# A change to a kernel

A Trainium2 kernel in Tile for eight cores. Each change is traced through the code before it is run; then its result is given, and at the end why.

## The inputs

From the reference program:

~~~python
D_MODEL = 1024
BATCH = 1
SEQ = 512
DEPTH = 2
GRID_W = 64
CTX_LEN = 256
HEAD_DIM = 64
BLOCK = 128
EPS = 1e-6
ROPE_THETA = 10000.0
NEG_INF = -1e30
A_HEADS = 4
A_KV_HEADS = 2
WINDOW = 128
B_HEADS = 4
B_Q_RANK = 192
B_KV_RANK = 128
B_NOPE = 64
B_ROPE = 32
B_V = 64
C_HEADS = 4
C_QK = 32
C_V = 64
D_HEADS = 4
D_KV_HEADS = 2
N_EXPERTS = 16
CAPACITY_FACTOR = 2
D_EXPERT = 1024
A_COLS = A_HEADS * HEAD_DIM + 2 * A_KV_HEADS * HEAD_DIM
B_COLS = B_Q_RANK + B_KV_RANK + B_ROPE
C_COLS = 4 * C_HEADS * C_QK + C_HEADS * C_V
D_COLS = D_HEADS * HEAD_DIM + 2 * D_KV_HEADS * HEAD_DIM
IN_COLS = A_COLS + B_COLS + C_COLS + D_COLS
COL_SPLITS = (A_COLS, A_COLS + B_COLS, A_COLS + B_COLS + C_COLS)
MIX_WIDTH = A_HEADS * HEAD_DIM + B_HEADS * B_V + C_HEADS * C_V + D_HEADS * HEAD_DIM
kernel_name = "hybrid_parallel_heads_diffusion_block"
_drawn_inputs = setup_float32
def setup_float32(seed: int = 0) -> dict:
    key = jax.random.key(0)
    ks = jax.random.split(key, 24)
    D, L = D_MODEL, DEPTH
    def nrm(i, shape, s):
        return jax.random.normal(ks[i], shape, jnp.float32) * s
    def gain(i, shape):
        return 1.0 + nrm(i, shape, 0.02)
    return {
        "x": nrm(0, (BATCH, SEQ, D), 1.0),
        "c": nrm(1, (BATCH, D), 1.0),
        "ctx": nrm(2, (BATCH, CTX_LEN, D), 1.0),
        "c_ctx": nrm(3, (D,), 1.0),
        "w_mod": nrm(4, (L, D, 6 * D), 0.5 * D ** -0.5),
        "b_mod": nrm(5, (L, 6 * D), 0.02),
        "g_attn": gain(6, (L, D)),
        "g_ffn": gain(7, (L, D)),
        "w_in": nrm(8, (L, D, IN_COLS), D ** -0.5),
        "a_sink": nrm(9, (L, A_HEADS), 0.5),
        "b_q_norm": gain(10, (L, B_Q_RANK)),
        "b_w_uq": nrm(11, (L, B_Q_RANK, B_HEADS * (B_NOPE + B_ROPE)), B_Q_RANK ** -0.5),
        "b_kv_norm": gain(12, (L, B_KV_RANK)),
        "b_w_ukv": nrm(13, (L, B_KV_RANK, B_HEADS * (B_NOPE + B_V)), B_KV_RANK ** -0.5),
        "c_lambda": nrm(14, (L, 4, C_QK), 0.1),
        "c_subln": gain(15, (L, C_V)),
        "d_q_norm": gain(16, (L, HEAD_DIM)),
        "d_k_norm": gain(17, (L, HEAD_DIM)),
        "w_out": nrm(18, (L, MIX_WIDTH, D), MIX_WIDTH ** -0.5),
        "w_router": nrm(19, (L, D, N_EXPERTS), D ** -0.5),
        "w_gate": nrm(20, (L, N_EXPERTS, D, D_EXPERT), D ** -0.5),
        "w_up": nrm(21, (L, N_EXPERTS, D, D_EXPERT), D ** -0.5),
        "w_down": nrm(22, (L, N_EXPERTS, D_EXPERT, D), D_EXPERT ** -0.5),
        "g_final": gain(23, (D,)),
    }
def setup_float32(seed=0):
    import zlib
    import numpy as np
    out = dict(_drawn_inputs(seed))
    spreads = {}
    factors = {'g_attn': 8.0,
     'g_ffn': 5.832,
     'a_sink': 8.0,
     'b_q_norm': 8.0,
     'b_w_uq': 2.691,
     'b_kv_norm': 8.0,
     'c_lambda': 2.997,
     'c_subln': 8.0,
     'd_q_norm': 8.0,
     'd_k_norm': 8.0,
     'g_final': 2.905}
    for name, (base, spread) in spreads.items():
        noise = np.random.default_rng([zlib.crc32(name.encode()), seed]).standard_normal(out[name].shape)
        drawn = base * np.exp(spread * noise) if base else spread * noise
        out[name] = __import__('jax').numpy.asarray(drawn.astype(out[name].dtype))
    for name, factor in factors.items():
        out[name] = (out[name] * factor).astype(out[name].dtype)
    return out
def setup_inputs():
    return {k: jnp.asarray(v).astype(jnp.bfloat16) for k, v in setup_float32(0).items()}
~~~

## The kernel

This version passes the check below. Parts that the changes do not touch are left out, as marked.

~~~python
import math
import ml_dtypes
import numpy as np
import concourse.bass as bass
from concourse import mybir
C8 = ("core_a", "core_b", "hbm")
G8 = [list(range(8))]
BF, F16, F32 = mybir.dt.bfloat16, mybir.dt.float16, mybir.dt.float32
ALU, ACTF, AX = mybir.AluOpType, mybir.ActivationFunctionType, mybir.AxisListType
P, D, T, NLAT, NCTX = 128, 1024, 96, 64, 32
EPS = 1e-6
DEPTH = 2
CHUNKS_COL = (0, 1, 3, 4)
NKB = 13
NVH = 12
VW = 129
def input_shard_spec():
    return {
        "x": (None, C8, None),
        "ctx": (None, C8, None),
        "c": (None, C8),
        "c_ctx": (C8,),
        "w_mod": (None, C8, None),
        "w_gate": (None, C8, None, None),
        "w_up": (None, C8, None, None),
        "w_down": (None, C8, None, None),
    }
# ... lines 28 to 43 left out
def window_masks():
    ms = np.zeros((8, P, 8, 16, 4), np.float32)
    for r in range(8):
        q = r * 64 + np.arange(64)
        k = np.arange(512)
        bad = np.abs(k[None, :] - q[:, None]) > 128
        m = np.where(bad, -1e30, 0.0)
        mk = m.reshape(64, 8, 4, 16).transpose(0, 1, 3, 2)
        ms[r, :64], ms[r, 64:] = mk, mk
    return ms.astype(ml_dtypes.bfloat16)
def kernel(tc, ins, outs):
    nc = tc.nc
    V, S, PE, PL, SY = nc.vector, nc.scalar, nc.tensor, nc.gpsimd, nc.sync
    def bc(ap, shape, *axes):
        for a in axes:
            ap = ap.unsqueeze(a)
        return ap.to_broadcast(shape)
# ... lines 61 to 70 left out
    sel_d = nc.inline_tensor(sel_np, name="sel")
    iota_np = np.tile(np.arange(64, dtype=np.float32)[None] - 1000.0, (P, 1))
    iota_d = nc.inline_tensor(iota_np, name="iotam")
    def pool(name, bufs=1, **kw):
        return tc.tile_pool(name=name, bufs=bufs, **kw)
    with pool("const") as cst, pool("wslot", 5) as wsl, pool("wfix") as wfx, pool("small", 2) as sm:
        psum = {}
        class Banks:
            def __init__(self, name, pairs, singles, proj=0):
                self.cm = pool(name, space=bass.MemoryType.PSUM)
                self.n = (pairs, singles, proj)
            def __enter__(self):
                psum["p"], psum["n"] = self.cm.__enter__(), self.n
            def __exit__(self, *a):
                self.cm.__exit__(*a)
        def big():
            return psum["p"].tile([P, 1024], F32, name="big", tag="big", bufs=psum["n"][0])
        def one(shape=None, dt=F32):
            return psum["p"].tile(shape or [P, 512], dt, name="one", tag="one", bufs=psum["n"][1])
        def pjt():
            return psum["p"].tile([P, 512], F32, name="pj", tag="pj", bufs=psum["n"][2])
        def gate(dst, ev):
            PL.tensor_copy(dst, ev)
        pid = SY.partition_id()
        ccb = cst.tile([P, 2], BF, name="ccb")
        SY.dma_start(out=ccb[:, 0:1], in_=ins["c"][:, :].rearrange("a p -> p a"))
        SY.dma_start(out=ccb[:, 1:2], in_=ins["c_ctx"][:].unsqueeze(1))
        wm = [wsl.tile([P, 8192], BF, name="wslot") for _ in range(2)]
        xin = wm[0][0:T, 6144:7168]
        SY.dma_start(out=xin[0:64, :], in_=ins["x"][0])
        SY.dma_start(out=xin[64:96, :], in_=ins["ctx"][0])
        SY.dma_start(out=wm[0][:, 0:2048], in_=ins["w_mod"][0, :, 0:2048])
        c16 = cst.tile([P, 3 * P], BF, name="c16")
        SY.dma_start(out=c16[:], in_=cst16_d[:, :])
        identb, trib, onesb = c16[:, 0:P], c16[:, P:2 * P], c16[:, 2 * P:3 * P]
        id32 = cst.tile([P, P], F32, name="id32")
        SY.dma_start(out=id32[:], in_=id32_d[:, :])
        rows = cst.tile([P, P], BF, name="rows")
        SY.dma_start(out=rows[0:16, :], in_=ins["g_attn"][:, :].rearrange("l (a b) -> (l a) b", b=P))
        SY.dma_start(out=rows[16:32, :], in_=ins["g_ffn"][:, :].rearrange("l (a b) -> (l a) b", b=P))
        SY.dma_start(out=rows[32:128, :], in_=ins["b_mod"][:, :].rearrange("l (a b) -> (l a) b", b=P))
        rows2 = cst.tile([8, P], BF, name="rows2")
        def win_src(l):
            return ins["w_in"][l].rearrange("(k p) c -> p k c", p=P)
        def load_bd(l):
            wbc = wfx.tile([P, 8, 1120], BF, name="wbc")
            return [wbc, None]
        def load_ad():
            return wsl.tile([P, 8, 1024], BF, name="wslot")
        def dma_b(w, l):
            SY.dma_start(out=w[0][:, :, 0:352], in_=win_src(l)[:, :, 512:864])
        def dma_d(w, l):
            SY.dma_start(out=w[1][:, :, 512:1024], in_=win_src(l)[:, :, 1632:2144])
        def dma_a(w, l):
            SY.dma_start(out=w[1][:, :, 0:512], in_=win_src(l)[:, :, 0:512])
        def dma_c(w, l):
            SY.dma_start(out=w[0][:, :, 352:864], in_=win_src(l)[:, :, 864:1376])
            SY.dma_start(out=w[0][:, :, 864:1120], in_=win_src(l)[:, :, 1376:1632])
        def load_b(l):
            uq = wfx.tile([P, 2, 384], BF, name="uq")
            SY.dma_start(out=uq[:, 0, :], in_=ins["b_w_uq"][l, 0:128])
            SY.dma_start(out=uq[0:64, 1, :], in_=ins["b_w_uq"][l, 128:192])
            ukv = wfx.tile([P, 512], BF, name="ukv")
            SY.dma_start(out=ukv[:], in_=ins["b_w_ukv"][l])
            return uq, ukv
        def load_wout(l, ev=None):
            w = wfx.tile([P, 8, D], BF, name="wout")
            s = ins["w_out"][l].rearrange("(k p) c -> p k c", p=P)
            if ev is not None:
                gate(w[:, 0:8:2, 0:1], bc(ev, [P, 4, 1], 1))
            for q in range(4):
                SY.dma_start(out=w[:, 2 * q:2 * q + 2, :], in_=s[:, 2 * q:2 * q + 2, :])
            return w
        def load_exp(l, i, ev=None):
            e, nm = divmod(i, 3)
            w = wsl.tile([P, 8, D], BF, name="wslot")
            s = ins[("w_gate", "w_up", "w_down")[nm]][l, e].rearrange("(k p) c -> p k c", p=P)
            if ev is not None:
                gate(w[:, 0:8:2, 0:1], bc(ev, [P, 4, 1], 1))
            for q in range(4):
                SY.dma_start(out=w[:, 2 * q:2 * q + 2, :], in_=s[:, 2 * q:2 * q + 2, :])
            return w
        rope = cst.tile([T, 96], F32, name="rope")
        SY.dma_start(out=rope[:], in_=rope_d[bass.ds(pid * T, T), :])
        bn_b = cst.tile([T, 2, 320], BF, name="bn_b")
        SY.dma_start(out=bn_b[:, :, 0:192], in_=ins["b_q_norm"][:, :].partition_broadcast(T))
        SY.dma_start(out=bn_b[:, :, 192:320], in_=ins["b_kv_norm"][:, :].partition_broadcast(T))
        win = load_bd(0)
        win[1] = load_ad()
        dma_b(win, 0)
        wb = load_b(0)
        dma_d(win, 0)
        dn_b = cst.tile([T, 2, 2, 64], BF, name="dn_b")
        SY.dma_start(out=dn_b[:, 0], in_=ins["d_q_norm"][:, :].partition_broadcast(T))
        SY.dma_start(out=dn_b[:, 1], in_=ins["d_k_norm"][:, :].partition_broadcast(T))
        cos64, sin64, cos32, sin32 = rope[:, 0:32], rope[:, 32:64], rope[:, 64:80], rope[:, 80:96]
        ones32 = cst.tile([P, P], F32, name="ones32")
        V.memset(ones32[:], 1.0)
        mhalf = cst.tile([P, 8], F32, name="mhalf")
        V.memset(mhalf[:], -0.5)
        NS = (64, 32)
        qA = [cst.tile([P, 2, 4, n], F16, name="qA%d" % n) for n in NS]
        qD = [cst.tile([P, 2, 4, n], F16, name="qD%d" % n) for n in NS]
        qB = [cst.tile([P, 2, 4, n], F16, name="qB%d" % n) for n in NS]
        qC = [cst.tile([P, 2, 4, 2, n], F16, name="qC%d" % n) for n in NS]
        qR = [cst.tile([T, 4, n], F16, name="qR%d" % n) for n in NS]
        for q in qC:
            PL.memset(q[:], 0.0)
        cols = cst.tile([P, P], F32, name="cols")
        mods = cst.tile([P, 2, 48, 2], F32, name="mods")
        xT = cst.tile([P, 8, T], F32, name="xT")
        cc4 = cst.tile([P, 4], BF, name="cc4")
        ident16 = cst.tile([P, P], F16, name="ident16")
        dn, sub = dn_b, cst.tile([T, 2, 64], F32, name="sub")
        neglam = cst.tile([T, 2], F32, name="neglam")
        wr = cst.tile([P, 2, 8, 16], F32, name="wr")
        wrm = cst.tile([P, 2, 8, 2, 16], F32, name="wrm")
        rbias = cst.tile([T, 2, 16], F32, name="rbias")
        snk = cst.tile([P, 2, 3], F32, name="snk")
        nsnk = cst.tile([P, 2, 3], F32, name="nsnk")
        maskS = cst.tile([P, 512], BF, name="maskS")
        iotam = cst.tile([P, 64], F32, name="iotam")
        cols2 = cst.tile([P, 8], F32, name="cols2")
        lam_init = [0.8 - 0.6 * math.exp(-0.3 * l) for l in range(2)]
        def mod_mm(dst, jobs):
            pt = one()
            for n, (w, c0) in enumerate(jobs):
                PE.matmul(pt[:, 4 * n:4 * n + 4], lhsT=w[:, c0:c0 + 128], rhs=cc4[:], start=True, stop=True)
            V.tensor_reduce(dst, pt[:, 0:4 * len(jobs)].rearrange("p (n h c) -> p n c h", h=2, c=2), AX.X, ALU.add)
        def gains(l, which):
            sc = mods[:, l, 8 + 24 * which:16 + 24 * which, :]
            g = cols[:, 16 * which + 8 * l:16 * which + 8 * l + 8]
            V.scalar_tensor_tensor(sc, sc, 1.0, bc(g, [P, 8, 2], 2), ALU.add, ALU.mult)
        def allgather_mod(dst, mine):
            with tc.collective(replica_groups=G8, shared_outs=[dst[:]], sems=1) as cc:
                inc = cc.remote_dma_broadcast_einops(dst[:], mine[:].rearrange("p a b -> p (a b)"), remote_sem=cc.sems[0], repeat="R p f -> S p R f")
                cc.wait_inc(cc.sems[0], inc, acquire=[dst[:]])
        def late_small(pj):
            rb = wm[1][:, 6144:6400].rearrange("p (l k e) -> p l k e", l=2, k=8)
            SY.dma_start(out=rb, in_=ins["w_router"][:, :, :].rearrange("l (k p) e -> p l k e", p=P))
            PL.tensor_copy(wr[:], rb)
            SY.dma_start(out=rows2[:], in_=ins["g_final"][:].rearrange("(a b) -> a b", b=P))
            SY.dma_start(out=maskS[:], in_=ms_d[bass.ds(pid * P, P), :])
            SY.dma_start(out=iotam[:], in_=iota_d[:, :])
            sub_b = wm[1][0:T, 6656:6784].rearrange("p (a b) -> p a b", a=2)
            lam_b = wm[1][0:T, 6400:6656].rearrange("p (a b c) -> p a b c", a=2, b=4)
            snk_b = wm[1][:, 6784:6792]
            SY.dma_start(out=snk_b, in_=ins["a_sink"][:, :].rearrange("a b -> (a b)").partition_broadcast(P))
            SY.dma_start(out=sub_b, in_=ins["c_subln"][:, :].partition_broadcast(T))
            SY.dma_start(out=lam_b, in_=ins["c_lambda"][:, :, :].partition_broadcast(T))
            lt = pj.tile([T, 2, 2, 32], F32, name="lt", tag="bd", bufs=2)
            lv = lam_b.rearrange("p l (a b) c -> p l a b c", b=2)
            PL.tensor_tensor(lt[:], lv[:, :, :, 0, :], lv[:, :, :, 1, :], ALU.mult)
            ls = cst.tile([T, 2, 2], F32, name="ls")
            V.tensor_reduce(ls[:], lt[:], AX.X, ALU.add)
            S.activation(ls[:], ls[:], ACTF.Exp)
            PL.tensor_tensor(neglam[:], ls[:, :, 1], ls[:, :, 0], ALU.subtract)
            for l in range(2):
                PL.tensor_scalar(neglam[:, l:l + 1], neglam[:, l:l + 1], -lam_init[l], 1.0, ALU.add, ALU.mult)
                PL.tensor_scalar(sub[:, l], sub_b[:, l], 1.0 - lam_init[l], 1.0, ALU.mult, ALU.mult)
            sv = snk_b.rearrange("p (l k j) -> p l k j", l=2, k=2)
            for j in range(2):
                PL.tensor_copy(snk[64 * j:64 * j + 64, :, 0:2], sv[64 * j:64 * j + 64, :, :, j])
            for kv in range(2):
                for j in range(2):
                    p0 = 64 * kv + 32 * j
                    PL.tensor_copy(snk[p0:p0 + 32, :, 2:3], sv[p0:p0 + 32, :, kv, j:j + 1])
            PL.tensor_scalar(nsnk[:], snk[:], -8.0, 1.0, ALU.mult, ALU.mult)
        def rsqrt_(t, v, scale, bias):
            u = sm.tile([t.shape[0], t.free_size()], F32, name="rsu%d" % t.free_size(), bufs=2)
            V.tensor_scalar(u[:], v, scale, bias, ALU.mult, ALU.add)
            PL.tensor_tensor(t, u[:], mhalf[0:t.shape[0], 0:t.free_size()], ALU.pow)
        rcn = cst.tile([T, 1], F32, name="rcn")
        class Norm:
            def __init__(self, w, actp, **kw):
                self.w = w
                self.sq = actp.tile([P, 8, T], F32, name="sq", **kw)
                self.pt = one()
            def chunk(self, d0, n):
                sq = self.sq[:, d0:d0 + n, 0:self.w]
                S.activation(sq, xT[:, d0:d0 + n, 0:self.w], ACTF.Square)
                if n == 2:
                    V.tensor_tensor(sq[:, 0], sq[:, 0], sq[:, 1], ALU.add)
                else:
                    V.tensor_tensor(sq[:, 0:2], sq[:, 0:2], sq[:, 2:4], ALU.add)
                    V.tensor_tensor(sq[:, 0], sq[:, 0], sq[:, 1], ALU.add)
                PE.matmul(self.pt[0:self.w, 0:1], lhsT=sq[:, 0], rhs=ones32[:, 0:1], start=(d0 == 0), stop=(d0 + n == 8))
            def done(self):
                rsqrt_(rcn[0:self.w], self.pt[0:self.w, 0:1], 1.0 / D, EPS)
        def residual(po, l, g0, d0, n, w, actp):
            pv_ = po[:, 0:128 * n].rearrange("p (n c) -> p n c", c=128)
            for sg in range(2 if w == T else 1):
                a, b = ((0, 64), (64, 96))[sg]
                tmp = actp.tile([P, n, b - a], F32, name="tmp%d" % sg, bufs=1)
                V.tensor_tensor(tmp[:], pv_[:, :, a:b], bc(mods[:, l, g0 + d0:g0 + d0 + n, sg], [P, n, b - a], 2), ALU.mult)
                (PL if sg else V).tensor_tensor(xT[:, d0:d0 + n, a:b], xT[:, d0:d0 + n, a:b], tmp[:], ALU.add)
        def split(hi, lo, src):
            S.copy(hi, src)
            V.tensor_tensor(lo, src, hi, ALU.subtract)
        scale = {"A": 0.125, "D": 0.125, "B": 96.0 ** -0.5, "C": 32.0 ** -0.5}
        KB = {"B": (0, 0), "D": (0, 5), "A": (1, 0), "C": (1, 2)}
        VB = {"B": (0, 0), "D": (0, 4), "A": (1, 0), "C": (1, 2)}
        NK = (7, 6)
        for l in range(DEPTH):
# ... lines 275 to 279 left out
            with pool("attn%d" % l) as at:
                hq = at.tile([P, 2, 8, T], F16, name="hq")
                hh, hl = hq[:, 0], hq[:, 1]
                xs = hq[0:T].rearrange("p a b c -> p (a b c)")[:, 0:D]
                lg = at.tile([T, 16], F32, name="lg")
                banks = Banks("psq%d" % l, 0, 4, 4)
                banks.__enter__()
                with pool("norm%d" % l) as nm_:
                    if l == 0:
                        ccs = nm_.tile([P, 2], F32, name="ccs")
                        S.activation(ccs[:], ccb[:], ACTF.Exp, scale=-1.0)
                        V.tensor_scalar(ccs[:], ccs[:], 1.0, None, ALU.add)
                        V.reciprocal(ccs[:], ccs[:])
                        V.tensor_tensor(ccs[:], ccs[:], ccb[:], ALU.mult)
                        V.tensor_copy(cc4[:, 0:2], ccs[:])
                        V.tensor_tensor(cc4[:, 2:4], ccs[:], cc4[:, 0:2], ALU.subtract)
                        mp0 = nm_.tile([P, 16, 2], F32, name="mp0")
                        ma0 = nm_.tile([P, 8, 32], F32, name="ma0")
                        mod_mm(mp0[:], [(wm[0], 128 * j) for j in range(16)])
                        allgather_mod(ma0, mp0)
                        pt = one([P, P], BF)
                        PE.transpose(pt[:], rows[:], identb)
                        V.tensor_copy(cols[:], pt[:])
                        PL.memset(rows[:], 0.0)
                        V.tensor_copy(ident16[:], identb)
                        pt = one([P, 8, T], BF)
                        for k in range(8):
                            PE.transpose(pt[:, k, :], xin[:, 128 * k:128 * k + 128], identb[0:T, 0:T])
                        V.tensor_copy(xT[:, 0:4], pt[:, 0:4])
                        S.copy(xT[:, 4:8], pt[:, 4:8])
                    if l == 0:
                        sqr = nm_.tile([T, D], F32, name="sqr")
                        rc0 = nm_.tile([T, 1], F32, name="rc0")
                        S.activation(sqr[:], xin, ACTF.Square, accum_out=rc0[:])
                        rsqrt_(rcn[:], rc0[:], 1.0 / D, EPS)
                    dgn = nm_.tile([T, T], F32, name="dgn")
# ... lines 316 to 332 left out
                    xg_ = nm_.tile([P, 8, T], F32, name="xg_")
                    h32 = nm_.tile([P, 8, T], F32, name="h32")
# ... lines 335 to 342 left out
                with pool("kv%d" % l) as kvt:
                    kT = [kvt.tile([P, NK[x], 8, T], F16, name="kT%d" % x) for x in range(2)]
                    vg = [kvt.tile([P, 6, 6 * VW], F16, name="vg%d" % x) for x in range(2)]
                    ksend1 = kvt.tile([P, NK[1], T], F16, name="ksend1")
                    vsend1 = kvt.tile([T, 6, VW], F16, name="vsend1")
                    with pool("proj%d" % l) as pj:
                        def proj(dst, wt, c0, n):
                            i = 0
                            for hx in (hh, hl):
                                for k in range(8):
                                    PE.matmul(dst, lhsT=hx[:, k, :], rhs=wt[:, k, c0:c0 + n], start=(i == 0), stop=(i == 15))
                                    i += 1
                        ksend = [pj.tile([P, NK[0], T], F16, name="ksend0"), ksend1]
                        vsend = [pj.tile([T, 6, VW], F16, name="vsend0"), vsend1]
# ... lines 357 to 359 left out
                        def vput(kind, src, n):
                            x, h0 = VB[kind]
                            S.copy(vsend[x][:, h0:h0 + n, 0:64], src)
                            V.tensor_tensor(vsend[x][:, h0:h0 + n, 65:129], src, vsend[x][:, h0:h0 + n, 0:64], ALU.subtract)
                        def do_rope(dst1, dst2, src, cos, sin, H, half):
                            t1 = pj.tile([T, 512], F32, name="rt1", tag="rt1", bufs=2)
                            t2 = pj.tile([T, 512], F32, name="rt2", tag="rt2", bufs=1)
                            a = t1[:, 0:H * 2 * half].rearrange("p (h s d) -> p h s d", h=H, s=2)
                            b = t2[:, 0:H * 2 * half].rearrange("p (h s d) -> p h s d", h=H, s=2)
                            V.tensor_tensor(a, src, bc(cos, [T, H, 2, half], 1, 1), ALU.mult)
                            V.tensor_tensor(b, src, bc(sin, [T, H, 2, half], 1, 1), ALU.mult)
                            PL.tensor_tensor(dst1, a[:, :, 0], b[:, :, 1], ALU.subtract)
                            PL.tensor_tensor(dst2, b[:, :, 0], a[:, :, 1], ALU.add)
                        def place(kind, qf, kf, qt, d):
                            nq, nk = qf.shape[1], kf.shape[1]
                            x, kb = KB[kind]
                            krow = pj.tile([T, nk, 2, d], F16, name="krow%d" % (nk * d), bufs=2 if nk == 2 else 1)
                            S.copy(krow[:, :, 0], kf)
                            V.tensor_tensor(krow[:, :, 1], kf, krow[:, :, 0], ALU.subtract)
                            qrow = pj.tile([T, 2, nq, 2, d], F16, name="qrow", tag="qrow", bufs=2)
                            qd = bc(qf, [T, nq, 2, d], 2)
                            S.copy(qrow[:, 0], qd)
                            V.tensor_tensor(qrow[:, 1], qd, qrow[:, 0], ALU.subtract)
                            nb = nk * 2 * d // 128
                            kr_ = krow[:].rearrange("p a b c -> p (a b c)")
                            qr_ = qrow[:].rearrange("p s a b c -> p (s a b c)")
                            pk = one([P, nb, T], F16)
                            for i in range(nb):
                                PE.transpose(pk[:, i], kr_[:, 128 * i:128 * i + 128], ident16[0:T, 0:T])
                            S.copy(ksend[x][:, kb:kb + nb].rearrange("p a (i t) -> p a t i", t=6), pk[:].rearrange("p a (t i) -> p a t i", t=6))
                            pq = one([P, 2, 4, T], F16)
                            for i in range(8):
                                PE.transpose(pq[:, i // 4, i % 4], qr_[:, 128 * i:128 * i + 128], ident16[0:T, 0:T])
                            for sg in range(ns):
                                a, b = ((0, 64), (64, 96))[sg]
                                eng = (S.copy, V.tensor_copy)[sg] if not last else V.tensor_copy
                                if kind == "C":
                                    for ab in range(2):
                                        r = slice(64 * ab, 64 * ab + 64)
                                        eng = V.tensor_copy if ab else S.copy
                                        for hl_ in range(2):
                                            eng(qt[sg][r, hl_, :, ab, :], pq[r, hl_, :, a:b])
                                else:
                                    eng(qt[sg][:], pq[:, :, :, a:b])
                        def exchange(x):
                            with tc.collective(replica_groups=G8, shared_outs=[kT[x][:], vg[x][:]], sems=2) as cc:
                                i1 = cc.remote_dma_broadcast_einops(kT[x][:], ksend[x][:], remote_sem=cc.sems[0], repeat="R p a c -> S p a R c")
                                i2 = cc.remote_dma_broadcast_einops(vg[x][:], vsend[x][:].rearrange("p h d -> p (h d)"), remote_sem=cc.sems[1],
                                                                    repeat="R (t i) c -> S (R i) t c", sizes={"t": 6, "i": 16})
                                cc.wait_inc(cc.sems[0], i1, acquire=[kT[x][:]])
                                cc.wait_inc(cc.sems[1], i2, acquire=[vg[x][:]])
                        pB = pjt()
                        proj(pB[0:T, 0:352], wbc, 0, 352)
                        junk = pj.tile([T, 384], F32, name="junk", tag="bd", bufs=2)
                        bl = pj.tile([T, 384], F32, name="bl", tag="bd", bufs=2)
                        bs = pj.tile([T, 2], F32, name="bs")
# ... lines 416 to 420 left out
                        lr = pj.tile([T, 2, 320], F16, name="lr")
# ... lines 422 to 426 left out
                        lT = pj.tile([P, 2, 3, T], F16, name="lT")
                        S.copy(lT[:, :, 0::2], pt[:, :, 0::2, 0:T])
                        V.tensor_copy(lT[0:64, :, 1], pt[0:64, :, 1, 0:T])
                        kr = pj.tile([T, 32], F32, name="kr")
# ... lines 431 to 443 left out
                        qr = pj.tile([T, 4, 2, 16], F32, name="qr")
                        do_rope(qr[:, :, 0], qr[:, :, 1], pqv[:, :, 64:96].rearrange("p h (s d) -> p h s d", s=2), cos32, sin32, 4, 16)
                        place("B", pqv[:, :, 0:64], pkvv[:, :, 0], qB, 64)
                        rst = pj.tile([T, 5, 3, 32], F16, name="rst")
# ... lines 448 to 463 left out
                        dsq = pj.tile([T, 6, 64], F32, name="dsq", tag="bd", bufs=2)
                        pDv = pD[0:T, 0:384].rearrange("p (h d) -> p h d", d=64)
                        S.activation(dsq[:], pDv, ACTF.Square)
                        ds_ = pj.tile([T, 6], F32, name="ds_")
                        V.tensor_reduce(ds_[:], dsq[:], AX.X, ALU.add)
                        rsqrt_(ds_[:], ds_[:], 1.0 / 64, EPS)
                        dnr = pj.tile([T, 6, 64], F32, name="dnr", tag="bd", bufs=2)
                        V.tensor_tensor(dnr[:], pDv, bc(ds_[:], [T, 6, 64], 2), ALU.mult)
                        PL.tensor_tensor(dnr[:, 0:4], dnr[:, 0:4], bc(dn[:, 0, l, :], [T, 4, 64], 1), ALU.mult)
                        PL.tensor_tensor(dnr[:, 4:6], dnr[:, 4:6], bc(dn[:, 1, l, :], [T, 2, 64], 1), ALU.mult)
                        vput("D", pD[0:T, 384:512].rearrange("p (h d) -> p h d", d=64), 2)
                        def qk64(kind, src, qt):
                            ro = pj.tile([T, 6, 2, 32], F32, name="ro", tag="rrow", bufs=1)
                            do_rope(ro[:, :, 0], ro[:, :, 1], src, cos64, sin64, 6, 32)
                            rv_ = ro[:].rearrange("p h s d -> p h (s d)")
                            place(kind, rv_[:, 0:4], rv_[:, 4:6], qt, 64)
                        qk64("D", dnr[:].rearrange("p h (s d) -> p h s d", s=2), qD)
                        exchange(0)
                        pA = pjt()
# ... lines 483 to 489 left out
                        if l == 0:
                            mp1 = at.tile([P, 80, 2], F32, name="mp1")
                            mod_mm(mp1[:], [(wm[0], 128 * j) for j in range(16, 48)] + [(wm[1], 128 * j) for j in range(48)])
                        rc = pj.tile([T, 16, 2, 16], F32, name="rc", tag="rrow", bufs=1)
# ... lines 494 to 498 left out
                        if l == 0:
                            late_small(pj)
                    banks.__exit__(None, None, None)
                    with pool("sdp%d" % l) as ap_, Banks("psa%d" % l, 2, 4):
                        om = ap_.tile([T, D], F32, name="om")
                        oc = ap_.tile([T, 4, 2, 64], F32, name="oc")
                        if l == 0:
                            ma1 = ap_.tile([P, 8, 160], F32, name="ma1")
                            allgather_mod(ma1, mp1)
# ... lines 508 to 515 left out
                        def flat(ap):
                            return ap.rearrange("p b c -> p (b c)")
                        def scores(kind, g, lat):
# ... lines 519 to 548 left out
                            nm = ap_.tile([P, 1], F32, name="nm", bufs=3)
# ... lines 550 to 552 left out
                            if kind == "A":
                                V.tensor_tensor(nm[:], nm[:], nsnk[:, l, sidx:sidx + 1], ALU.min)
                                se = ap_.tile([P, 1], F32, name="se", bufs=4)
                                S.activation(se[:], nm[:], ACTF.Exp, bias=snk[:, l, sidx:sidx + 1], scale=scale[kind])
                            nms = ap_.tile([P, 1], F32, name="nms", bufs=3)
                            V.tensor_scalar(nms[:], nm[:], scale[kind], None, ALU.mult)
                            n = parts[-1][1]
                            pr = ap_.tile([P, 768], F16, name="pr", bufs=2)
                            rd = ap_.tile([P, 1], F32, name="rd", bufs=4)
# ... lines 562 to 566 left out
                        def probs(kind, g, lat, x, vh, pr, rd):
                            pT = ap_.tile([P, 6, P], F16, name="pT", bufs=2)
                            pt = one([P, 6, P], F16)
                            c0 = 512 if lat else 0
                            cols_ = ([pr[:, t:512:4] for t in range(4)] if lat else []) + [pr[:, c0 + t:c0 + 256:2] for t in range(2)]
                            for i, c in enumerate(cols_):
                                PE.transpose(pt[:, i], c, ident16[:])
                            if lat:
                                S.copy(pT[:, 0:3], pt[:, 0:3])
                                V.tensor_copy(pT[:, 3:6], pt[:, 3:6])
                            else:
                                V.tensor_copy(pT[:, 0:2], pt[:, 0:2])
                            return pT
                        def values(kind, g, lat, x, vh, pr, rd, pT):
                            nkt = range(6) if lat else range(4, 6)
                            nv = len(vh)
                            pov = one()[:, 0:nv * 64].rearrange("p (h d) -> p h d", d=64)
                            for ti, t in enumerate(nkt):
                                for part, c0 in enumerate((0, 65)):
                                    PE.matmul(pov, lhsT=pT[:, ti, :], rhs=vgv[x][:, t, vh[0]:vh[0] + nv, c0:c0 + 64], start=(ti == 0 and part == 0), stop=(ti == len(nkt) - 1 and part == 1))
                            ncombo = 2 if lat else 4
                            rw = 64 if lat else 32
                            for c in range(ncombo):
                                if lat:
                                    vb = c if kind == "B" else 0
                                else:
                                    vb = c if kind == "B" else c // 2
                                hidx = (2 * g + c) if lat else ((4 * g + c) if kind == "C" else c)
                                p0 = rw * c
                                d0 = slice(0, 64) if lat else slice(64, 96)
                                if kind == "C":
                                    dst = oc[d0, hidx // 2, hidx % 2, :]
                                else:
                                    m0 = {"A": 0, "B": 256, "D": 768}[kind] + 64 * hidx
                                    dst = om[d0, m0:m0 + 64]
                                if c % 2:
                                    V.tensor_scalar(dst, pov[p0:p0 + rw, vb], rd[p0:p0 + rw], None, ALU.mult)
                                else:
                                    S.activation(dst, pov[p0:p0 + rw, vb], ACTF.Copy, scale=rd[p0:p0 + rw])
                        def differ():
                            cd = ap_.tile([T, 4, 64], F32, name="cd", tag="cd", bufs=2)
                            V.scalar_tensor_tensor(cd[0:w], oc[0:w, :, 1], neglam[0:w, l:l + 1], oc[0:w, :, 0], ALU.mult, ALU.add)
                            cq = ap_.tile([T, 4, 64], F32, name="cq", tag="cd", bufs=2)
                            S.activation(cq[0:w], cd[0:w], ACTF.Square)
                            cs = ap_.tile([T, 4], F32, name="cs")
                            V.tensor_reduce(cs[0:w], cq[0:w], AX.X, ALU.add)
                            rsqrt_(cs[0:w], cs[0:w], 1.0 / 64, EPS)
                            V.tensor_tensor(cd[0:w], cd[0:w], bc(sub[0:w, l, :], [w, 4, 64], 1), ALU.mult)
                            V.tensor_tensor(om[0:w, 512:768].rearrange("p (h d) -> p h d", d=64), cd[0:w], bc(cs[0:w], [w, 4, 64], 2), ALU.mult)
                        mh = ap_.tile([P, 8, T], F16, name="mh")
                        ml = ap_.tile([P, 8, T], F16, name="ml")
                        def collect(c0):
                            pt = one([P, 2, P], F32)
                            for i in range(2):
                                PE.transpose(pt[:, i, 0:w], om[0:w, 128 * (c0 + i):128 * (c0 + i) + 128], id32[0:w, 0:w])
                            split(mh[:, c0:c0 + 2, 0:w], ml[:, c0:c0 + 2, 0:w], pt[:, :, 0:w])
                        def outp(po, dcc, ks, fin):
                            for k in ks:
                                for mx in (mh, ml):
                                    PE.matmul(po[:, 128 * dcc:128 * dcc + w], lhsT=wo[:, k, 128 * dcc:128 * dcc + 128], rhs=mx[:, k, 0:w], start=False,
                                              stop=(fin and k == ks[-1] and mx is ml), skip_group_check=True)
                        units = []
                        for kind, nl, nc_ in (("B", 2, 1), ("D", 2, 1), ("C", 4, 2), ("A", 2, 1)):
                            units += [(kind, g, True) for g in range(nl)]
                            if not last:
                                units += [(kind, g, False) for g in range(nc_)]
# ... lines 633 to 638 left out
                        def rest_of_modulation():
                            sel = ap_.tile([2, T], F32, name="sel")
                            SY.dma_start(out=sel[:], in_=sel_d[:, :])
                            rb2 = ap_.tile([2, 32], F32, name="rb2")
                            V.tensor_reduce(mods[:, 0, 16:48, :].rearrange("p a b -> p (a b)"), ma1[:, :, 0:64].rearrange("p r f -> p f r"), AX.X, ALU.add)
                            V.tensor_reduce(mods[:, 1].rearrange("p a b -> p (a b)"), ma1[:, :, 64:160].rearrange("p r f -> p f r"), AX.X, ALU.add)
                            PL.tensor_tensor(mods[:, 0, 16:48, :], mods[:, 0, 16:48, :], bc(cols[:, 48:80], [P, 32, 2], 2), ALU.add)
                            PL.tensor_tensor(mods[:, 1], mods[:, 1], bc(cols[:, 80:128], [P, 48, 2], 2), ALU.add)
                            gains(0, 1)
                            gains(1, 0)
                            gains(1, 1)
                            pt = one()
                            for ll in range(2):
                                for sg in range(2):
                                    PL.tensor_tensor(wrm[:, ll, :, sg], wr[:, ll], bc(mods[:, ll, 32:40, sg], [P, 8, 16], 2), ALU.mult)
                                for k in range(8):
                                    PE.matmul(pt[0:2, 16 * ll:16 * ll + 16], lhsT=mods[:, ll, 24 + k, 0:2], rhs=wr[:, ll, k, :], start=(k == 0), stop=(k == 7))
                            V.tensor_copy(rb2[:], pt[0:2, 0:32])
                            pt = one()
                            PE.matmul(pt[0:T, 0:32], lhsT=sel[:], rhs=rb2[:], start=True, stop=True)
                            V.tensor_copy(rbias[:], pt[0:T, 0:32].rearrange("p (l e) -> p l e", l=2))
                        A_, B_ = {}, {}
                        nu = len(real)
                        for i in range(nu + 2):
# ... lines 663 to 666 left out
                            if i >= 2:
                                values(*A_[i - 2], B_[i - 2])
                                if l == 0 and i == 9:
                                    rest_of_modulation()
# ... lines 671 to 676 left out
                                if i - 2 == nu - 1:
                                    ahead = [j for j in due if tail[j] in "BD"]
                                    for j in ahead:
                                        due.remove(j)
                                        collect({"B": 2, "D": 6}[tail[j]])
                                    po = big()
                                    for z in range(2):
                                        PE.matmul(po[:, 512 * z:512 * z + 512], lhsT=rows[:], rhs=bc(identb, [P, 4, P], 1), start=True, stop=False, skip_group_check=True)
# ... lines 685 to 707 left out
                with pool("ffn%d" % l) as ff, Banks("psf%d" % l, 2, 4):
                    KEY = ((0, 4, 64),) if last else ((0, 4, 64), (4, 6, 32))
                    oneh = [ff.tile([P, b - a, 2, n], F16, name="oneh%d" % n) for a, b, n in KEY]
                    sgat = [ff.tile([P, b - a, 2, n], F16, name="sgat%d" % n) for a, b, n in KEY]
                    rm = ff.tile([T, 1], F32, name="rm")
                    V.tensor_reduce(rm[0:w], lg[0:w], AX.X, ALU.max, negate=True)
                    af = ff.tile([T, 16], F32, name="af")
                    rsum = ff.tile([T, 1], F32, name="rsum")
# ... lines 716 to 718 left out
                    ag = ff.tile([P, nt, 2], F32, name="ag")
                    with tc.collective(replica_groups=G8, shared_outs=[ag[:]], sems=1) as cc:
                        inc = cc.remote_dma_broadcast_einops(ag[:], af[0:w], remote_sem=cc.sems[0], rearrange="R (t i) (S e) -> S (R i) t e", sizes={"t": nt, "i": 16, "e": 2})
                        cc.wait_inc(cc.sems[0], inc, acquire=[ag[:]])
                    xg = ff.tile([P, nt, D], F16, name="xg", tag="xgsc")
                    with tc.collective(replica_groups=G8, shared_outs=[xg[:]], sems=1) as cc:
                        inc = cc.remote_dma_broadcast_einops(xg[:], xs[0:w], remote_sem=cc.sems[0], repeat="R (t i) c -> S (R i) t c", sizes={"t": nt, "i": 16})
                        cc.wait_inc(cc.sems[0], inc, acquire=[xg[:]])
                    if not last:
                        ev = ag[:, 0, 0:1]
# ... lines 729 to 736 left out
                    rank = ff.tile([P, nt, 2], F32, name="rank")
                    rj = ff.tile([P, 512], F32, name="rj")
                    rk = ff.tile([P, 512], F32, name="rk")
                    nag = ff.tile([P, nt], F32, name="nag")
# ... lines 741 to 751 left out
                    msk = ff.tile([P, nt, 2], BF, name="msk")
# ... lines 753 to 763 left out
                    slot = ff.tile([P, nt, 2], F32, name="slot")
                    V.scalar_tensor_tensor(slot[:], msk[:], -1000.0, pcv, ALU.mult, ALU.add)
                    sg4 = ff.tile([P, nt, 2], F32, name="sg4")
# ... lines 767 to 771 left out
                    xe = ff.tile([P, 8, 2, T], F16, name="xe")
# ... lines 773 to 788 left out
                    ys = [ff.tile([2 * n, D], F16, name="ys%d" % n) for _, _, n in KEY]
                    hids = []
                    for e in range(2):
                        wg, wu = wexp[3 * e:3 * e + 2]
                        hid = ff.tile([P, 8, T], F16, name="hid", bufs=2)
                        hids.append(hid)
                        for z in range(2):
# ... lines 796 to 803 left out
                            sg = ff.tile([P, 4, T], F32, name="sg", bufs=2)
# ... lines 805 to 807 left out
                        if e == 0:
                            sgT = []
                            for j, (a, b, n) in enumerate(KEY):
                                sT_ = ff.tile([2 * n, b - a, P], F16, name="sgT%d" % n)
# ... lines 812 to 821 left out
                    sc_ = ff.tile([P, nt, D], F16, name="sc_", tag="xgsc")
                    rv = [ff.tile([w, 8, 512], F16, name="rv%d" % h) for h in range(2)]
                    for h in range(2):
# ... lines 825 to 837 left out
                        with tc.collective(replica_groups=G8, shared_outs=[rv[h][:]], sems=1) as cc:
                            inc = cc.remote_dma_broadcast_einops(rv[h][:], sc_[:, :, hc], remote_sem=cc.sems[0], rearrange="R (S i) t c -> S (t i) R c")
                            cc.wait_inc(cc.sems[0], inc, acquire=[rv[h][:]])
                    nrm = Norm(w, ff)
                    for h in range(2):
# ... lines 843 to 852 left out
        with pool("fin") as fn, Banks("psz", 1, 2):
# ... lines 854 to 856 left out
            xn = fn.tile([P, 8, NLAT], F32, name="xn")
# ... lines 858 to 861 left out
            fo = fn.tile([NLAT, D], BF, name="fo")
            S.activation(fo[:, 0:512], pt[0:64, 0:512], ACTF.Copy, scale=rcn[0:64])
            V.tensor_scalar(fo[:, 512:1024], pt[0:64, 512:1024], rcn[0:64], None, ALU.mult)
            fa = fn.tile([NLAT, 8, D], BF, name="fa")
            with tc.collective(replica_groups=G8, shared_outs=[fa[:]], sems=1) as cc:
                inc = cc.remote_dma_broadcast_einops(fa[:], fo[:], remote_sem=cc.sems[0], repeat="R p c -> S p R c")
                cc.wait_inc(cc.sems[0], inc, acquire=[fa[:]])
            SY.dma_start(out=outs[0][0].rearrange("(r p) c -> p r c", r=8), in_=fa[:])
~~~

## The check

Each version is built for the chip and then run in the instruction-level simulator with its race detector on. The run must end, and the outputs must be finite and agree with the reference within bounds. A version can fail by a data race, a semaphore race, a deadlock, NaN or inf, wrong values, a read of memory that it has not written, or a refusal by the build. The simulator fills memory that was never written with NaN and refuses most reads of bytes that still belong to an earlier tile. Tile gives a tile its slot at its first write; tiles of one tag take their slots in the order in which the code first writes them, while other ready work may be reordered; a deadlock over slots is found when the kernel is built. The race detector takes semaphore waits and drains, with what follows from them, as order. Queue order serves between TensorE's matmuls and transposes, except in the row-tile case below; on another engine it does not order a compute instruction's write after an earlier compute instruction's read, whatever the distance. It also counts as data races, when nothing orders them, two engines on one PSUM bank and 32-partition quadrant, reads included; two matmuls from different row tiles of one tiling mode into one bank and quadrant; and two Pool instructions in which different Q7 cores both read or both write the same 16 partitions, the cores being counted from each operand's start partition. A wait on an engine's compute instruction covers its earlier compute instructions. Most reads of SBUF or PSUM bytes last written under another tensor's name are refused, padding included.

## Change 1, to the kernel above

~~~diff
--- before.py
+++ after.py
@@ -157,6 +157,10 @@
         SY.dma_start(out=bn_b[:, :, 192:320], in_=ins["b_kv_norm"][:, :].partition_broadcast(T))
         win = load_bd(0)
         win[1] = load_ad()
+        scratch = wsl.tile([P, 4096], F32, name="wslot")
+        ma1 = scratch[:, 0:1280].rearrange("p (r f) -> p r f", r=8)
+        mp1 = scratch[:, 1280:1440].rearrange("p (a b) -> p a b", b=2)
+        sel, rb2 = scratch[0:2, 1536:1536 + T], scratch[0:2, 1664:1696]
         dma_b(win, 0)
         wb = load_b(0)
         dma_d(win, 0)
@@ -202,9 +206,9 @@
             g = cols[:, 16 * which + 8 * l:16 * which + 8 * l + 8]
             V.scalar_tensor_tensor(sc, sc, 1.0, bc(g, [P, 8, 2], 2), ALU.add, ALU.mult)
         def allgather_mod(dst, mine):
-            with tc.collective(replica_groups=G8, shared_outs=[dst[:]], sems=1) as cc:
-                inc = cc.remote_dma_broadcast_einops(dst[:], mine[:].rearrange("p a b -> p (a b)"), remote_sem=cc.sems[0], repeat="R p f -> S p R f")
-                cc.wait_inc(cc.sems[0], inc, acquire=[dst[:]])
+            with tc.collective(replica_groups=G8, shared_outs=[dst], sems=1) as cc:
+                inc = cc.remote_dma_broadcast_einops(dst, mine.rearrange("p a b -> p (a b)"), remote_sem=cc.sems[0], repeat="R p f -> S p R f")
+                cc.wait_inc(cc.sems[0], inc, acquire=[dst])
         def late_small(pj):
             rb = wm[1][:, 6144:6400].rearrange("p (l k e) -> p l k e", l=2, k=8)
             SY.dma_start(out=rb, in_=ins["w_router"][:, :, :].rearrange("l (k p) e -> p l k e", p=P))
@@ -296,7 +300,7 @@
                         mp0 = nm_.tile([P, 16, 2], F32, name="mp0")
                         ma0 = nm_.tile([P, 8, 32], F32, name="ma0")
                         mod_mm(mp0[:], [(wm[0], 128 * j) for j in range(16)])
-                        allgather_mod(ma0, mp0)
+                        allgather_mod(ma0[:], mp0[:])
                         pt = one([P, P], BF)
                         PE.transpose(pt[:], rows[:], identb)
                         V.tensor_copy(cols[:], pt[:])
@@ -478,6 +482,9 @@
                             rv_ = ro[:].rearrange("p h s d -> p h (s d)")
                             place(kind, rv_[:, 0:4], rv_[:, 4:6], qt, 64)
                         qk64("D", dnr[:].rearrange("p h (s d) -> p h s d", s=2), qD)
+                        if l == 0:
+                            mod_mm(mp1, [(wm[0], 128 * j) for j in range(16, 48)] + [(wm[1], 128 * j) for j in range(48)])
+                            allgather_mod(ma1, mp1)
                         exchange(0)
                         pA = pjt()
                         proj(pA[0:T, :], wad, 0, 512)
@@ -487,9 +494,6 @@
                         proj(pC[0:T, :], wbc, 352, 512)
                         pCv = pjt()
                         proj(pCv[0:T, 0:256], wbc, 864, 256)
-                        if l == 0:
-                            mp1 = at.tile([P, 80, 2], F32, name="mp1")
-                            mod_mm(mp1[:], [(wm[0], 128 * j) for j in range(16, 48)] + [(wm[1], 128 * j) for j in range(48)])
                         rc = pj.tile([T, 16, 2, 16], F32, name="rc", tag="rrow", bufs=1)
                         do_rope(rc[:, :, 0], rc[:, :, 1], pC[0:T, :].rearrange("p (h s d) -> p h s d", h=16, s=2), cos32, sin32, 16, 16)
                         vput("C", pCv[0:T, 0:256].rearrange("p (h d) -> p h d", d=64), 4)
@@ -497,14 +501,30 @@
                         place("C", rcv[:, 0:8], rcv[:, 8:16], qC, 32)
                         exchange(1)
                         if l == 0:
+                            SY.dma_start(out=sel, in_=sel_d[:, :])
+                            V.tensor_reduce(mods[:, 0, 16:48, :].rearrange("p a b -> p (a b)"), ma1[:, :, 0:64].rearrange("p r f -> p f r"), AX.X, ALU.add)
+                            V.tensor_reduce(mods[:, 1].rearrange("p a b -> p (a b)"), ma1[:, :, 64:160].rearrange("p r f -> p f r"), AX.X, ALU.add)
+                            PL.tensor_tensor(mods[:, 0, 16:48, :], mods[:, 0, 16:48, :], bc(cols[:, 48:80], [P, 32, 2], 2), ALU.add)
+                            PL.tensor_tensor(mods[:, 1], mods[:, 1], bc(cols[:, 80:128], [P, 48, 2], 2), ALU.add)
+                            gains(0, 1)
+                            gains(1, 0)
+                            gains(1, 1)
+                            pt = one()
+                            for ll in range(2):
+                                for sg in range(2):
+                                    PL.tensor_tensor(wrm[:, ll, :, sg], wr[:, ll], bc(mods[:, ll, 32:40, sg], [P, 8, 16], 2), ALU.mult)
+                                for k in range(8):
+                                    PE.matmul(pt[0:2, 16 * ll:16 * ll + 16], lhsT=mods[:, ll, 24 + k, 0:2], rhs=wr[:, ll, k, :], start=(k == 0), stop=(k == 7))
+                            V.tensor_copy(rb2, pt[0:2, 0:32])
+                            pt = one()
+                            PE.matmul(pt[0:T, 0:32], lhsT=sel, rhs=rb2, start=True, stop=True)
+                            V.tensor_copy(rbias[:], pt[0:T, 0:32].rearrange("p (l e) -> p l e", l=2))
+                        if l == 0:
                             late_small(pj)
                     banks.__exit__(None, None, None)
-                    with pool("sdp%d" % l) as ap_, Banks("psa%d" % l, 2, 4):
+                    with pool("sdp%d" % l) as ap_, Banks("psa%d" % l, 3, 2):
                         om = ap_.tile([T, D], F32, name="om")
                         oc = ap_.tile([T, 4, 2, 64], F32, name="oc")
-                        if l == 0:
-                            ma1 = ap_.tile([P, 8, 160], F32, name="ma1")
-                            allgather_mod(ma1, mp1)
                         ev = kT[1][:, 5, 7, 0:1]
                         if l == 0:
                             wo = load_wout(0, ev)
@@ -616,7 +636,7 @@
                         mh = ap_.tile([P, 8, T], F16, name="mh")
                         ml = ap_.tile([P, 8, T], F16, name="ml")
                         def collect(c0):
-                            pt = one([P, 2, P], F32)
+                            pt = one([P, 2, P], F32) if c0 in (2, 6) else big()[:, 0:256].rearrange("p (a b) -> p a b", a=2)
                             for i in range(2):
                                 PE.transpose(pt[:, i, 0:w], om[0:w, 128 * (c0 + i):128 * (c0 + i) + 128], id32[0:w, 0:w])
                             split(mh[:, c0:c0 + 2, 0:w], ml[:, c0:c0 + 2, 0:w], pt[:, :, 0:w])
@@ -636,27 +656,6 @@
                         for i, u in enumerate(units):
                             if isinstance(u, str):
                                 tail[real.index(units[i - 1])] = u
-                        def rest_of_modulation():
-                            sel = ap_.tile([2, T], F32, name="sel")
-                            SY.dma_start(out=sel[:], in_=sel_d[:, :])
-                            rb2 = ap_.tile([2, 32], F32, name="rb2")
-                            V.tensor_reduce(mods[:, 0, 16:48, :].rearrange("p a b -> p (a b)"), ma1[:, :, 0:64].rearrange("p r f -> p f r"), AX.X, ALU.add)
-                            V.tensor_reduce(mods[:, 1].rearrange("p a b -> p (a b)"), ma1[:, :, 64:160].rearrange("p r f -> p f r"), AX.X, ALU.add)
-                            PL.tensor_tensor(mods[:, 0, 16:48, :], mods[:, 0, 16:48, :], bc(cols[:, 48:80], [P, 32, 2], 2), ALU.add)
-                            PL.tensor_tensor(mods[:, 1], mods[:, 1], bc(cols[:, 80:128], [P, 48, 2], 2), ALU.add)
-                            gains(0, 1)
-                            gains(1, 0)
-                            gains(1, 1)
-                            pt = one()
-                            for ll in range(2):
-                                for sg in range(2):
-                                    PL.tensor_tensor(wrm[:, ll, :, sg], wr[:, ll], bc(mods[:, ll, 32:40, sg], [P, 8, 16], 2), ALU.mult)
-                                for k in range(8):
-                                    PE.matmul(pt[0:2, 16 * ll:16 * ll + 16], lhsT=mods[:, ll, 24 + k, 0:2], rhs=wr[:, ll, k, :], start=(k == 0), stop=(k == 7))
-                            V.tensor_copy(rb2[:], pt[0:2, 0:32])
-                            pt = one()
-                            PE.matmul(pt[0:T, 0:32], lhsT=sel[:], rhs=rb2[:], start=True, stop=True)
-                            V.tensor_copy(rbias[:], pt[0:T, 0:32].rearrange("p (l e) -> p l e", l=2))
                         A_, B_ = {}, {}
                         nu = len(real)
                         for i in range(nu + 2):
@@ -666,8 +665,6 @@
                                 B_[i - 1] = probs(*A_[i - 1])
                             if i >= 2:
                                 values(*A_[i - 2], B_[i - 2])
-                                if l == 0 and i == 9:
-                                    rest_of_modulation()
                                 if tail.get(i - 3) == "C":
                                     differ()
                                 if i - 2 == nu - 1:
~~~

### Trace

1. The diff, hunk by hunk.
 - Hunk 1: new tile `scratch` [P, 4096] F32 under tag `wslot`, with views `ma1` (columns 0:1280), `mp1` (1280:1440), `sel` (1536:1632), `rb2` (1664:1696).
 - Hunk 2: `allgather_mod` takes views instead of tiles.
 - Hunk 3: the first call passes `ma0[:]`, `mp0[:]`.
 - Hunk 4: the second `mod_mm` (80 jobs) and its gather move to just before `exchange(0)`.
 - Hunk 5: the old `mp1` tile and its `mod_mm` go.
 - Hunk 6: the body of `rest_of_modulation` moves after `exchange(1)` and before `late_small(pj)`; `Banks("psa")` goes from (2, 4) to (3, 2); the old `ma1` and its gather go.
 - Hunk 7: `collect` takes `big()` unless c0 is 2 or 6.
 - Hunks 8 and 9: `rest_of_modulation` and its call at i == 9 go.

2. Size and views of `scratch`. A `wslot` tile is 8192 BF = 16384 bytes per partition; 4096 F32 is 16384 bytes as well, so the slot does not grow. The views end at 1280, 1440, 1632 and 1696, and none overlap. `ma1` is 8 x 160 = 1280 and `mp1` is 80 x 2 = 160. Shapes agree with the reads `ma1[:, :, 0:64]` (32 x 2) and `ma1[:, :, 64:160]` (48 x 2).

3. Slots of `wslot`. Does the extra tile starve another? The tag has 5. `wm[0]`, `wm[1]`, `win[1]` and `scratch` make four before any printed expert load. In the order of the code `scratch` is first written when `mod_mm` reduces into `mp1`; no slot has to come free for it. Later expert tiles wait for releases, and the last printed reads of `scratch` are in the moved block, which waits for no expert weight. The sites that call `load_exp` are left out, so their exact order is not judged.

4. The early `mod_mm`. `pt = one()` holds 4 x 80 = 320 F32 columns, inside 512 and one bank. The operands are `wm[0]`, `wm[1]` and `cc4`; `cc4` is written at the head of layer 0. The loads of the rest of `wm` lie in left-out lines, and Tile orders the matmuls after whichever were traced earlier. `late_small` reuses `wm[1][:, 6144:...]`, while the last job reads `wm[1]` columns 6016:6144, so those ranges are disjoint. The reduce reads PSUM on Vector and writes SBUF, which the Trainium skill page on PSUM permits.

5. The gather. `mine.rearrange("p a b -> p (a b)")` gives [P, 160] contiguous, and `dst` is [P, 8, 160]. `cc.wait_inc(..., acquire=[dst])` puts the wait before the reads of `ma1`. One semaphore from `sems=1` serves this collective; `exchange(0)` opens its own pair. The source and destination share a tile but not bytes (columns 1280:1440 against 0:1280).

6. Operands of the moved block, one by one: who writes each before it?
 - `ma1`: the gather, waited on.
 - `cols[:, 48:80]` and `cols[:, 80:128]`: `V.tensor_copy(cols[:], pt[:])` in the norm stage of l == 0.
 - `sel`: the DMA at the head of the block, into [2, 96], as `sel_np` was loaded before.
 - `rb2`: `V.tensor_copy(rb2, pt[0:2, 0:32])`, before the matmul that reads it. Both `sel` and `rb2` are F32 on partitions 0:2, so the contraction agrees.
 - `mods[:, 0, 16:48]` and `mods[:, 1]`: the two reductions write them first.
 - `wr`: read by `PL.tensor_tensor(wrm[:, ll, :, sg], wr[:, ll], ...)` and as `rhs=wr[:, ll, k, :]`.

7. Where is `wr` written? The allocation is `wr = cst.tile([P, 2, 8, 16], F32, name="wr")`, with no fill beside it. The one printed writer is `PL.tensor_copy(wr[:], rb)` inside `late_small`, whose source `rb` comes by DMA from `ins["w_router"]`, also issued there.

8. In what order do the two stand now? In the earlier code `late_small(pj)` ran in the projection stage and `rest_of_modulation` at i == 9 of the attention loop, so `wr` was ready. After the change the lines are: `exchange(1)`, `if l == 0:` the moved block, then `if l == 0: late_small(pj)`. For ll = 0, sg = 0 the first Pool multiply reads `wr[:, 0]`; for ll = 0, k = 0 the first matmul reads `wr[:, 0, 0, :]`; both continue to ll = 1, k = 7. The copy into `wr` is traced only after all of them.

9. Could the scheduler put the copy first? Tile derives dependencies from traced order: a read traced first, then a write of the same bytes, makes a write-after-read edge, which keeps `late_small`'s copy behind the multiplies. Reordering of ready work therefore cannot help. The block runs only at l == 0, so no earlier layer has filled `wr` either. Every schedule reads bytes of `wr` that no printed line has written.

10. Could a left-out line fill it? `late_small` is printed whole and writes the full tile `wr[:]`, the source for both layers. No printed line before it writes `wr`; unseen lines are not guessed at.

11. The remaining places. PSUM in `psa`: 3 x 2 + 2 = 8 banks, against 2 x 2 + 4 = 8. In `collect`, `big()[:, 0:256]` gives [P, 2, 128], 1 KiB, inside one bank, and its transposes write F32. With two singles, `probs` and `values` take one each and release after evacuation, so they rotate; `scores` is partly left out and is not judged. The two `one()` tiles of the moved block come from the four in `psq`.

12. Weighing. The space, the views, the gather and the bank counts hold as far as printed. The certain fault is the moved block's read of `wr` ahead of its only printed writer, met during layer 0 in the Pool multiply or the first router matmul, before any output exists. The likely report is a read of memory never written, which precedes any NaN showing downstream; a refusal of the unwritten tile at build is the lesser alternative. The forecast is a failure by that read.

Verdict before the run: it reads memory that it has not written, or goes out of bounds (chance of passing: 3 in 100).

### Result

The version read memory that it had not written, or went out of bounds.

~~~text
concourse.bass_interp.WorkerFailure: Worker process crashed during simulation: 1 (exit code 1), 2 (exit code 1), 3 (exit code 1), 5 (exit code 1), 6 (exit code 1)
Worker 1 raised RuntimeError: Attempt to read data for sbuf tensor wr_166 (id: 40) accessed memory that's uninitialized
(The other workers' errors are in this exception's `raised`, and on stderr.)
~~~

## Trying a fix

Steps 7 to 9 found this fault: worker 1's uninitialized read of `wr_166` (id 40) is the moved block's use of `wr` ahead of `PL.tensor_copy(wr[:], rb)`. The repair must trace `late_small(pj)` first. It needs nothing the block produces, so calling it at the block's head suffices.

~~~diff
--- before.py
+++ after.py
@@ -502,4 +502,5 @@
                         exchange(1)
                         if l == 0:
+                            late_small(pj)
                             SY.dma_start(out=sel, in_=sel_d[:, :])
                             V.tensor_reduce(mods[:, 0, 16:48, :].rearrange("p a b -> p (a b)"), ma1[:, :, 0:64].rearrange("p r f -> p f r"), AX.X, ALU.add)
@@ -520,6 +521,4 @@
                             PE.matmul(pt[0:T, 0:32], lhsT=sel, rhs=rb2, start=True, stop=True)
                             V.tensor_copy(rbias[:], pt[0:T, 0:32].rearrange("p (l e) -> p l e", l=2))
-                        if l == 0:
-                            late_small(pj)
                     banks.__exit__(None, None, None)
                     with pool("sdp%d" % l) as ap_, Banks("psa%d" % l, 3, 2):
~~~

The copy fills all of `wr` before the Pool multiplies and router matmuls are traced, so both now wait for it. `late_small` writes `wm[1]` from column 6144 on, past the last modulation operand, and runs once as before. No tile is added. What remains is what the first fault may hide in the rest of the run: a race or wrong values. A pass is likelier than not. Chance of passing: 77 in 100.

The patched version passed the check.

The run confirms that with `late_small(pj)` called at the head of the moved block, the check passes; the patched version was not run on a chip. The patch cures the fault: `wr` is filled before it is read. No part of the change is given up. Only the load of `rb` and the copy into `wr` had to come first; the rest of `late_small` came along, so moving those lines alone is another place to mend, not tried.

## Why change 1 failed

The check refuses most reads of memory never written, and Tile takes its dependencies from the traced order. Before the change, `late_small(pj)` in the projection stage protected these reads, because `rest_of_modulation` followed at `i == 9`.

A chip's result would be harmed: the code computes `wrm` and `rbias` from whatever SBUF held there, so the routing would be wrong unless those bytes happened to hold the right values (not run).

The trace in hindsight. The forecast was right. Step 8 decided it, and step 9 rightly adds that the traced read holds the later copy back.

The counts of steps 3 and 11 hold on recount. The sites of `load_exp` and parts of `scores` were left out and left unjudged. The pass of the patched version settles the doubts over slots, PSUM banks and the early gather, as far as the simulator goes.

To carry over. When a block that reads a tile is moved earlier, find the lines that fill what it reads and check that they are still traced first, also where they sit inside a helper.
